# A change to a kernel

A Trainium2 kernel in Tile. Each change is traced through the code before it is run; then its result is given, and at the end why.

## The inputs

From the reference program:

~~~python
D_MODEL = 1024
BATCH = 1
SEQ = 128
DEPTH = 1
DEC_BATCH = 1
DEC_SEQ = 2048
PAST_LEN = 128
GRID_W = 64
N_MIXERS = 2
HGRN_EXPAND = 128
HGRN_HEADS = D_MODEL // HGRN_EXPAND
HGRN_DK = HGRN_EXPAND
HGRN_DV = D_MODEL // HGRN_HEADS
CHUNK = 32
N_HGRN = (DEPTH + N_MIXERS - 1) // N_MIXERS
N_CONV = DEPTH // N_MIXERS
CONV_W = 3
D_FF = 2816
N_MOD = 6
EPS = 1e-6
kernel_name = "hybrid_hgrn2_shortconv_dit_step"
_drawn_inputs = setup_inputs
def setup_inputs(seed: int = 0) -> dict:
    key = jax.random.key(seed)
    ks = jax.random.split(key, 22)
    hk = HGRN_HEADS * HGRN_DK
    hv = HGRN_HEADS * HGRN_DV
    def nrm(k, shape, scale):
        return jax.random.normal(k, shape, jnp.float32) * scale
    return {
        "x_prompt": nrm(ks[0], (BATCH, SEQ, D_MODEL), 1.0),
        "x_sample": nrm(ks[1], (DEC_BATCH, DEC_SEQ, D_MODEL), 1.0),
        "state_hgrn": nrm(ks[2], (DEC_BATCH, N_HGRN, 2, HGRN_HEADS, HGRN_DK, HGRN_DV), 0.5),
        "c": nrm(ks[3], (DEC_BATCH, D_MODEL), 1.0),
        "c_ctx": nrm(ks[4], (D_MODEL,), 1.0),
        "ada_w": nrm(ks[5], (DEPTH, D_MODEL, N_MOD * D_MODEL), 0.5 * D_MODEL ** -0.5),
        "ada_b": nrm(ks[6], (DEPTH, N_MOD * D_MODEL), 0.02),
        "norm_mix_w": 1.0 + nrm(ks[7], (DEPTH, D_MODEL), 0.05),
        "norm_ffn_w": 1.0 + nrm(ks[8], (DEPTH, D_MODEL), 0.05),
        "hgrn_w_in": nrm(ks[9], (N_HGRN, D_MODEL, 3 * hk + 2 * hv), D_MODEL ** -0.5),
        "hgrn_lower_bounds": nrm(ks[10], (2, N_HGRN + 1, hk), 0.1),
        "hgrn_gnorm_w": 1.0 + nrm(ks[11], (N_HGRN, HGRN_DV), 0.05),
        "hgrn_w_out": nrm(ks[12], (N_HGRN, hv, D_MODEL), hv ** -0.5),
        "sconv_w_in": nrm(ks[13], (N_CONV, D_MODEL, 3 * D_MODEL), D_MODEL ** -0.5),
        "sconv_conv_w": nrm(ks[14], (N_CONV, CONV_W, D_MODEL), CONV_W ** -0.5),
        "sconv_conv_b": nrm(ks[15], (N_CONV, D_MODEL), 0.01),
        "sconv_w_out": nrm(ks[16], (N_CONV, D_MODEL, D_MODEL), D_MODEL ** -0.5),
        "ffn_w_up": nrm(ks[17], (DEPTH, D_MODEL, 2 * D_FF), D_MODEL ** -0.5),
        "ffn_conv_w": nrm(ks[18], (DEPTH, CONV_W, D_FF), CONV_W ** -0.5),
        "ffn_conv_b": nrm(ks[19], (DEPTH, D_FF), 0.01),
        "ffn_w_down": nrm(ks[20], (DEPTH, D_FF, D_MODEL), D_FF ** -0.5),
        "final_norm_w": 1.0 + nrm(ks[21], (D_MODEL,), 0.05),
    }
def setup_inputs(seed=0):
    import zlib
    import numpy as np
    out = dict(_drawn_inputs(seed))
    spreads = {}
    factors = {'state_hgrn': 8.0, 'norm_ffn_w': 4.145, 'hgrn_gnorm_w': 5.545, 'ffn_conv_b': 26.512}
    for name, (base, spread) in spreads.items():
        noise = np.random.default_rng([zlib.crc32(name.encode()), seed]).standard_normal(out[name].shape)
        drawn = base * np.exp(spread * noise) if base else spread * noise
        out[name] = __import__('jax').numpy.asarray(drawn.astype(out[name].dtype))
    for name, factor in factors.items():
        out[name] = (out[name] * factor).astype(out[name].dtype)
    return out
~~~

## The kernel

This version passes the check below. Parts that the changes do not touch are left out, as marked.

~~~python
from contextlib import ExitStack
import concourse.bass as bass
import concourse.tile as tile
from concourse import mybir
from concourse.masks import make_identity
from concourse._compat import with_exitstack
F32 = mybir.dt.float32
F16 = mybir.dt.float16
U32 = mybir.dt.uint32
AF = mybir.ActivationFunctionType
ALU = mybir.AluOpType
PSUM = bass.MemoryType.PSUM
DRAM = bass.MemoryType.DRAM
P = 128
D = 1024
KT = D // P
HEADS = 8
NLAT = 2048
NCTX = 128
NTOK = NLAT + NCTX
NCB = 22
ROW = 64
# ... lines 23 to 25 left out
PIECES = [(0, 512), (512, 512), (1024, 512), (1536, 512), (2048, 128)]
CTX = 4
PV_ADAB = 0
PV_NM = 48
PV_NF = 56
PV_FW = 64
# ... lines 32 to 36 left out
PV_N = 209
# ... lines 38 to 53 left out
):
    nc = tc.nc
    V = nc.vector
    A = nc.scalar
    T = nc.tensor
    G = nc.gpsimd
    sb = ctx.enter_context(tc.tile_pool(name="sb", bufs=1))
    ps = ctx.enter_context(tc.tile_pool(name="ps", bufs=4, space=PSUM))
    dr = ctx.enter_context(tc.tile_pool(name="dr", bufs=1, space=DRAM))
    uid = [0]
    def tl(shape, dt, tag, bufs=1):
        uid[0] += 1
        return sb.tile(shape, dt, tag=tag, name=f"{tag}_{uid[0]}", bufs=bufs)
    def pt(shape, tag, dt=F32):
# ... lines 68 to 84 stand in the diff
    V.tensor_copy(I16, I32)
    ones = tl([P, P], F32, "ones")
    G.memset(ones, 1.0)
    mh = tl([P, 4], F32, "mh")
    G.memset(mh, -0.5)
    m32 = tl([P, 512], F32, "m32")
    G.memset(m32, 0.0)
    G.memset(m32.rearrange("p (b c) -> p b c", c=32)[:, :, 0:1], 1.0)
    mk = tl([P, 2, 64], F32, "mk")
    G.memset(mk, 1.0)
    for hf in range(2):
        sl = slice(64 * hf, 64 * hf + 64)
        G.affine_select(out=mk[sl, 0], in_=mk[sl, 0], compare_op=ALU.is_ge, fill=0.0,
                        base=0, pattern=[[1, 64]], channel_multiplier=-1)
        G.affine_select(out=mk[sl, 1], in_=mk[sl, 1], compare_op=ALU.is_ge, fill=0.0,
                        base=0, pattern=[[-1, 64]], channel_multiplier=1)
# ... lines 101 to 103 left out
    pv = tl([P, PV_N], F32, "pv")
    nc.sync.dma_start(pv, pvec)
    cst = tl([P, 2, KT], F32, "cst")
    lbx = tl([P, 2, 2, 8], F32, "lbx")
    lbv = pv[:, PV_LB : PV_LB + 32].rearrange("p (d i h) -> p d i h", d=2, i=2)
    lbm = tl([P, 2, 8], F32, "lbm")
    V.tensor_tensor(lbm, lbv[:, :, 0], lbv[:, :, 1], ALU.max)
    for i in range(2):
        V.tensor_tensor(lbx[:, :, i], lbv[:, :, i], lbm, ALU.subtract)
    A.activation(lbx, lbx, AF.Exp)
    V.tensor_tensor(lbm, lbx[:, :, 0], lbx[:, :, 1], ALU.add)
    V.reciprocal(lbm, lbm)
# ... lines 116 to 125 stand in the diff
    cws = tl([P, 66], F32, "cws")
    V.tensor_scalar_mul(cws, pv[:, PV_CW : PV_CW + 66], IWS)
    mod = tl([P, 48, 2], F32, "mod")
    def ada_add(j0, j1, acc):
        V.tensor_tensor(
            mod[:, j0:j1], acc,
            pv[:, PV_ADAB + j0 : PV_ADAB + j1].unsqueeze(2).to_broadcast([P, j1 - j0, 2]),
            ALU.add)
    def ada_first(chunk):
        pr = [pt([2, 512], "pj") for _ in range(2)]
        for k in range(KT):
            raw = rt([P, D], F32, "wp")
            nc.sync.dma_start(raw, ada01[chunk, k])
            for i in range(2):
                T.matmul(pr[i], cst[:, :, k], raw[:, i * 512 : (i + 1) * 512],
                         start=(k == 0), stop=(k == KT - 1))
        row = rt([2, D], F32, "wr")
        for i in range(2):
            A.activation(row[:, i * 512 : (i + 1) * 512], pr[i], AF.Copy)
        pc = pt([P, KT, 2], "sc")
        for k in range(KT):
            T.transpose(pc[:, k], row[:, k * P : (k + 1) * P], I32[:2, :2])
        ada_add(8 * chunk, 8 * chunk + 8, pc)
    def ada_one(j):
        raw = rt([P, D], F32, "wr")
        nc.sync.dma_start(raw, adaT[(j - 16) * P : (j - 15) * P, :])
        for s in range(2):
            junk = rt([P, D], F16, "og")
            V.scalar_tensor_tensor(junk, raw, 1.0, cs[s], ALU.mult, ALU.mult,
                                   accum_out=mod[:, j, s : s + 1])
    wmod = tl([P, 2, 8, 2], F32, "wmod")
    def norm_scale(i, col, chunk):
# ... lines 158 to 174 stand in the diff
        pr = pt([1, 512], "pj")
        for k in range(KT):
            sq = rt([P, 512], F32, tags[k % len(tags)])
            A.activation(sq[:, :n], xs[k][:, :n], AF.Square)
            T.matmul(pr[:, :n], ones[:, 0:1], sq[:, :n], start=(k == 0), stop=(k == KT - 1))
        row = rt([1, 512], F32, "og")
        A.activation(row[:, :n], pr[:, :n], AF.Copy)
        pss = pt([P, 4], "sc")
        for j in range(nb):
            T.matmul(pss[:, j : j + 1], row[:, j * P : (j + 1) * P], ones[0:1, 0:1],
                     start=True, stop=True)
        return pss
    def sumsq(xs, n, tags, eng):
        nb = n // P
        acc = rt([P, 512], F32, tags[2])
        A.activation(acc[:, :n], xs[0][:, :n], AF.Square)
        for k in range(1, KT):
            sq = rt([P, 512], F32, tags[k % 2])
            A.activation(sq[:, :n], xs[k][:, :n], AF.Square)
            eng.tensor_tensor(acc[:, :n], acc[:, :n], sq[:, :n], ALU.add)
        pss = pt([P, 4], "sc")
        for j in range(nb):
            T.matmul(pss[:, j : j + 1], acc[:, j * P : (j + 1) * P], ones[:, 0:1],
                     start=True, stop=True)
        return pss
    def modulated(xs, bc, n, i, chunk, s, alloc, ttag):
        hs = []
# ... lines 202 to 211 left out
    def load_w(src, dsthi, dstlo, scale=WS):
# ... lines 213 to 215 left out
        if isinstance(scale, float):
            A.activation(dsthi, r3, AF.Copy, scale=scale)
        else:
            A.activation(dsthi, r3, AF.Identity, scale=scale)
        V.scalar_tensor_tensor(dstlo, r3, scale, dsthi, ALU.mult, ALU.subtract)
    def mm3(out, whl, hhl, n, first, last):
        T.matmul(out, whl[0], hhl[:, 0, :n], start=first, stop=False)
        T.matmul(out, whl[0], hhl[:, 1, :n], start=False, stop=False)
        T.matmul(out, whl[1], hhl[:, 0, :n], start=False, stop=last)
    H = {}
    XS = {}
    def load_x(p):
        t0, n = PIECES[p]
# ... lines 229 to 267 stand in the diff
        return t.rearrange("p (b h c) -> p b h c", h=2, c=64)
    def qtr(t):
        return t.rearrange("p (b h g c) -> p b h g c", h=2, g=2, c=32)
    PC = {}
    spill = {}
    WT = {}
    def head_weights(hd):
        wq = []
        for i in range(3):
            w = rt([P, 2, KT, P], F16, "wp")
            load_w(w_in[hd, i], w[:, 0], w[:, 1])
            wq.append(w)
        wvg = [rt([P, KT, 2 * P], F16, "wp") for _ in range(2)]
        for i in range(2):
# ... lines 282 to 288 stand in the diff
        small = n != 512
        wq, wvg = WT[hd]
        st = PC.setdefault((hd, p), {})
        for i in ((0, 1), (2,))[part]:
            pj = pt([P, 512], "pj")
            for k in range(KT):
                mm3(pj[:, :n], (wq[i][:, 0, k], wq[i][:, 1, k]), hp[k], n, k == 0, k == KT - 1)
# ... lines 296 to 305 stand in the diff
        sg = tl([P, n], F32, "sgc", 2) if small else rt([P, 512], F32, "sg")
        for j0 in range(0, nb, 2):
            m = min(2, nb - j0)
            pj = pt([P, 2, 2, P], "pj")
            for jj in range(m):
                tok = slice((j0 + jj) * P, (j0 + jj + 1) * P)
                o = pj[:, :, jj, :]
                for k in range(KT):
                    T.matmul(o, hp[k][:, 0, tok], wvg[0][:, k], start=(k == 0), stop=False)
                    T.matmul(o, hp[k][:, 0, tok], wvg[1][:, k], start=False, stop=False)
                    T.matmul(o, hp[k][:, 1, tok], wvg[0][:, k], start=False, stop=(k == KT - 1))
            A.activation(vt[:, j0 * P : (j0 + m) * P].rearrange("p (b c) -> p b c", c=P),
                         pj[:, 0, :m], AF.Copy, scale=IWS)
            A.activation(sg[:, j0 * P : (j0 + m) * P].rearrange("p (b c) -> p b c", c=P),
# ... lines 320 to 344 stand in the diff
        D32 = W5[:, :, :, :, last]
        rD = tl([P, 2, 2, 2, 1], F32, "rD", 2)
        Dh = tl([P, 2, 2, 1], F32, "Dh", 2)
# ... lines 348 to 375 stand in the diff
        st = PC[hd, p]
        c = slice(u * nt, (u + 1) * nt)
        if u == 0:
            if p != CTX:
                st["op"] = rt([P, 512], F32, "op")
# ... lines 381 to 411 stand in the diff
                    cc_ = slice(j * P + 64 * hf, j * P + 64 * hf + 64)
# ... lines 413 to 466 stand in the diff
        n = nb * P
# ... lines 468 to 481 stand in the diff
                                   ALU.mult, ALU.mult)
        o16 = rt([P, 2, 512], F16, "o16")
        A.activation(o16[:, 0, :n], og[:, :n], AF.Copy)
        V.tensor_tensor(o16[:, 1, :n], og[:, :n], o16[:, 0, :n], ALU.subtract)
        st["o16"] = o16
    def turn(hd, p):
        nb = PIECES[p][1] // P
        n = nb * P
        o16 = PC[hd, p]["o16"]
        pT = pt([P, 2, 512], "sc", F16)
        for i in range(2):
            for j in range(nb):
                c = slice(j * P, (j + 1) * P)
                T.transpose(pT[:, i, c], o16[:, i, c], I16)
        oT = rt([P, 2, 512], F16, "oT")
        A.activation(oT[:, :, :n], pT[:, :, :n], AF.Copy)
        sp = dr.tile([P, 2, n], F16, tag=f"sp{hd}_{p}", name=f"sp{hd}_{p}")
        nc.sync.dma_start(sp, oT[:, :, :n])
        spill[hd, p] = sp
    def back(hd, p):
        st = PC[hd, p]
        if p == CTX - 1:
            SB = rt([P, 4, P], F32, "SB")
            nc.sync.dma_start(SB[:, 3], state[1, hd])
            st["SB"] = SB
        SB, op, kvb, qb, D128 = st["SB"], st["op"], st["kvb"], st["qb"], st["D128b"]
        if p > 0:
            SBn = rt([P, 4, P], F32, "SB")
            PC[hd, p - 1]["SB"] = SBn
        for j in range(3, -1, -1):
            dst = SB[:, j - 1] if j > 0 else (SBn[:, 3] if p > 0 else None)
# ... lines 513 to 568 stand in the diff
    for i, chunk in enumerate((2, 5)):
        V.tensor_scalar_mul(g64[:, i], mod[:, 8 * chunk : 8 * chunk + 8], IWS)
    wo = []
    for m in range(KT):
        w = rt([P, 2, KT, P], F16, "wp")
        load_w(w_out[m], w[:, 0], w[:, 1], gw64)
        wo.append(w)
    X = {}
# ... lines 577 to 593 stand in the diff
        t0, n = PIECES[p]
        X[p] = []
        for m in range(KT):
            x = tl([P, 512], F32, "H", 32) if n == 512 else tl([P, n], F32, "Hc", 8)
            nc.sync.dma_start(x, xT[m * P : (m + 1) * P, t0 : t0 + n])
            X[p].append(x)
    def project(p, heads, ms=range(KT)):
        n = PIECES[p][1]
        s = int(p == CTX)
        for m in ms:
            pj = pt([P, 512], "pj")
            for k in heads:
                mm3(pj[:, :n], (wo[m][:, 0, k], wo[m][:, 1, k]), OG[p, k], n,
                    k == heads[0], k == heads[-1])
            x = X[p][m]
# ... lines 609 to 664 stand in the diff
        cbias = pv[:, PV_CB + cb : PV_CB + cb + 1]
        pa = pt([P, 512], "pj")
        pg = pt([P, 512], "pj")
        for pp, w in ((pa, wa), (pg, wg)):
            for k in range(KT):
# ... lines 670 to 676 stand in the diff
                               ALU.mult, ALU.add)
        V.scalar_tensor_tensor(y3[:, :, : row - 1], a3[:, :, 1:], w2, y3[:, :, : row - 1],
                               ALU.mult, ALU.add)
        A.activation(y[:, :n], y[:, :n], AF.Silu)
        V.scalar_tensor_tensor(y[:, :n], pg[:, :n], IWS, y[:, :n], ALU.mult, ALU.mult)
        u = rt([P, 2, 512], F16, utag)
# ... lines 683 to 688 stand in the diff
            wa = rt([P, 2, KT, P], F16, "wp")
            load_w(w_up[cb, 0], wa[:, 0], wa[:, 1])
            wg = rt([P, 2, KT, P], F16, "wp")
            load_w(w_up[cb, 1], wg[:, 0], wg[:, 1])
            ws.append((wa, wg))
        wd = []
        for cb in (c2, c2 + 1):
# ... lines 696 to 714 stand in the diff
    from concourse.bass_utils import run_bass_kernel_spmd as run
    g = {k: np.asarray(v) for k, v in inputs.items()}
    f = np.ascontiguousarray
    def cols(a):
        return a.reshape(-1, P).T
    xT = f(np.concatenate([g["x_sample"][0], g["x_prompt"][0]], axis=0).T)
    ada01 = f(g["ada_w"][0][:, : 2 * D].reshape(KT, P, 2, D).transpose(2, 0, 1, 3))
    adaT = f(g["ada_w"][0][:, 2 * D :].T)
    cc = f(np.concatenate([g["c"], g["c_ctx"][None]], axis=0))
# ... lines 724 to 733 left out
    state = f(g["state_hgrn"][0, 0])
# ... lines 735 to 738 left out
    args = {k: nc.dram_tensor(k, a.shape, mybir.dt.from_np(a.dtype), kind="ExternalInput").ap()
            for k, a in arrays.items()}
    for k, shape in outs.items():
        args[k] = nc.dram_tensor(k, shape, F32, kind="ExternalOutput").ap()
# ... lines 743 to 747 left out
~~~

## The check

Each version is built for the chip and then run in the instruction-level simulator with its race detector on. The run must end, and the outputs must be finite and agree with the reference within bounds. A version can fail by a data race, a semaphore race, a deadlock, NaN or inf, wrong values, a read of memory that it has not written, or a refusal by the build. The simulator fills memory that was never written with NaN and refuses most reads of bytes that still belong to an earlier tile. Tile gives a tile its slot at its first write; tiles of one tag take their slots in the order in which the code first writes them, while other ready work may be reordered; a deadlock over slots is found when the kernel is built. The race detector takes semaphore waits and drains, with what follows from them, as order. Queue order serves between TensorE's matmuls and transposes, except in the row-tile case below; on another engine it does not order a compute instruction's write after an earlier compute instruction's read, whatever the distance. It also counts as data races, when nothing orders them, two engines on one PSUM bank and 32-partition quadrant, reads included; two matmuls from different row tiles of one tiling mode into one bank and quadrant; and two Pool instructions in which different Q7 cores both read or both write the same 16 partitions, the cores being counted from each operand's start partition. A wait on an engine's compute instruction covers its earlier compute instructions. Most reads of SBUF or PSUM bytes last written under another tensor's name are refused, padding included.

## Change 1, to the kernel above

~~~diff
--- before.py
+++ after.py
@@ -68,17 +68,29 @@
         uid[0] += 1
         return ps.tile(shape, dt, tag=tag, name=f"{tag}_{uid[0]}", bufs=4)
     BUFS = {
-        "q": 2, "f": 4, "v": 2, "k": 1, "W": 1, "V": 1, "qh": 1, "kh": 1, "ks": 1, "kT": 1,
+        "q": 2, "f": 2, "v": 2, "k": 1, "W": 1, "V": 1, "qh": 1, "kh": 1, "kT": 1,
         "SB": 2, "og": 1, "o16": 1, "oT": 1,
         "op": 5, "qb": 4, "kvb": 4, "sg": 5,
-        "qi": 2, "qx": 1, "kx": 1, "Am": 2, "SF": 3,
+        "q3": 2, "k3": 1, "qx": 1, "Am": 2, "SF": 3,
         "wp": 8, "wr": 2,
     }
     def rt(shape, dt, tag):
         return tl(shape, dt, tag, BUFS[tag])
-    EV = ["q", "q", "f", "f", "f", "f", "v", "v"]
-    OD = ["k", "W", "V", "qh", "kh", "ks", "kT", "op"]
     LV = ["op", "qb", "kvb", "sg"]
+    def eight(group, shape, dt):
+        if group == "lv":
+            return lambda k: rt(shape, dt, LV[k % 4])
+        tags = {"even": ["q", "q", "v", "v", "f", None, "f", None],
+                "odd": ["k", "W", "V", "qh", "kh", "kT", "k3", "op"]}[group]
+        pair = []
+        def get(k):
+            if tags[k] is None:
+                return pair[-1][:, 1]
+            if tags[k] == "f":
+                pair.append(rt([P, 2] + shape[1:], dt, "f"))
+                return pair[-1][:, 0]
+            return rt(shape, dt, tags[k])
+        return get
     I32 = tl([P, P], F32, "I32")
     make_identity(nc, I32)
     I16 = tl([P, P], F16, "I16")
@@ -116,10 +128,8 @@
     V.tensor_tensor(lbm, lbm, lbx[:, :, 0], ALU.mult)
     c0 = tl([P, 2, 8], F32, "c0")
     c1 = tl([P, 2, 8], F32, "c1")
-    c1n = tl([P, 2, 8], F32, "c1n")
     V.tensor_scalar(c0, lbm, 0.5, 0.5, ALU.mult, ALU.add)
     V.tensor_scalar(c1, lbm, -0.5, 0.5, ALU.mult, ALU.add)
-    V.tensor_scalar(c1n, lbm, 0.5, -0.5, ALU.mult, ALU.add)
     A.activation(cst, pv[:, PV_C : PV_C + 16].rearrange("p (s k) -> p s k", s=2), AF.Silu)
     gw64 = tl([P, 1], F32, "gw64")
     V.tensor_scalar_mul(gw64, pv[:, PV_GN : PV_GN + 1], WS)
@@ -158,17 +168,18 @@
         V.scalar_tensor_tensor(
             wmod[:, i], mod[:, 8 * chunk : 8 * chunk + 8], 1.0,
             pv[:, col : col + 8].unsqueeze(2).to_broadcast([P, 8, 2]), ALU.add, ALU.mult)
-    def rstd_bc(pss, n):
+    def rstd_bc(pss, n, tag):
         nb = n // P
         r = tl([P, 4], F32, "rs", 2)
         V.tensor_scalar(r[:, :nb], pss[:, :nb], 1.0 / D, EPS, ALU.mult, ALU.add)
         r2 = tl([P, 4], F32, "rs2", 2)
         G.tensor_tensor(r2[:, :nb], r[:, :nb], mh[:, :nb], ALU.pow)
+        dg = rt([P, 4, P], F32, tag)
+        V.tensor_tensor(dg[:, :nb], I32.unsqueeze(1).to_broadcast([P, nb, P]),
+                        r2[:, :nb].unsqueeze(2).to_broadcast([P, nb, P]), ALU.mult)
         bc = pt([P, 512], "sc")
         for j in range(nb):
-            dg = tl([P, P], F32, "dg", 1)
-            V.tensor_scalar_mul(dg, I32, r2[:, j : j + 1])
-            T.matmul(bc[:, j * P : (j + 1) * P], ones, dg, start=True, stop=True)
+            T.matmul(bc[:, j * P : (j + 1) * P], ones, dg[:, j], start=True, stop=True)
         return bc
     def sumsq_pe(xs, n, tags):
         nb = n // P
@@ -229,39 +240,23 @@
         XS[p] = []
         if p == CTX:
             xc = rt([P, KT, n], F32, "wr")
+            get = lambda k: xc[:, k]
+        else:
+            get = eight(("even", "odd", "lv", "lv")[p], [P, 512], F32)
         for k in range(KT):
-            if p == CTX:
-                x = xc[:, k]
-            else:
-                x = rt([P, 512], F32, (EV, OD, LV + LV, LV + LV)[p][k])
+            x = get(k)
             nc.sync.dma_start(x[:, :n], xT[k * P : (k + 1) * P, t0 : t0 + n])
             XS[p].append(x)
     def norm1(p, pss):
         n = PIECES[p][1]
-        bc = rstd_bc(pss, n)
+        bc = rstd_bc(pss, n, "o16")
         def alloc(k):
             if n == 512:
                 return tl([P, 2, 512], F16, "H", 32)
             return tl([P, 2, n], F16, "Hc", 8)
         H[p] = modulated(XS[p], bc, n, 0, 0, int(p == CTX), alloc, ["SB"])
     SQ = ["o16", "oT", "og", "SB"]
-    load_x(0)
-    ps0 = sumsq_pe(XS[0], 512, SQ)
-    ada_first(1)
-    ada_first(0)
-    norm_scale(0, PV_NM, 1)
-    load_x(1)
-    norm1(0, ps0)
     SQ3 = ["o16", "oT", "og"]
-    norm1(1, sumsq(XS[1], 512, SQ3, V))
-    load_x(2)
-    load_x(CTX)
-    cs = []
-    for s in range(2):
-        t = rt([P, D], F32, "wp")
-        nc.sync.dma_start(t, cc[s : s + 1, :].partition_broadcast(P))
-        A.activation(t, t, AF.Silu)
-        cs.append(t)
     def blk(t):
         return t.rearrange("p (b h c) -> p b h c", h=2, c=32)
     def half(t):
@@ -282,7 +277,7 @@
             load_w(w_in[hd, 3 + i], wvg[0][:, :, i * P : (i + 1) * P],
                    wvg[1][:, :, i * P : (i + 1) * P])
         WT[hd] = (wq, wvg)
-    def project_in(hd, p, part):
+    def project_in(hd, p, part, mid=()):
         t0, n = PIECES[p]
         nb = n // P
         hp = H[p]
@@ -296,10 +291,15 @@
             if i == 0:
                 st["q"] = tl([P, n], F32, "qc", 1) if small else rt([P, 512], F32, "q")
                 A.activation(st["q"], pj[:, :n], AF.Silu, scale=IWS)
+                run(mid)
             else:
-                ft = tl([P, n], F32, "fc", 2) if small else rt([P, 512], F32, "f")
+                d = i - 1
+                if d == 0:
+                    st["f"] = tl([P, 2, n], F32, "fc", 1) if small else rt([P, 2, 512], F32, "f")
+                ft = st["f"][:, d]
                 A.activation(ft, pj[:, :n], AF.Tanh, scale=0.5 * IWS)
-                st["f", i - 1] = ft
+                A.activation(ft, ft, AF.Identity, bias=c0[:, d, hd : hd + 1],
+                             scale=c1[:, d, hd : hd + 1])
         if part == 0:
             return
         vt = tl([P, n], F32, "vc", 1) if small else rt([P, 512], F32, "v")
@@ -320,25 +320,20 @@
                          pj[:, 1, :m], AF.Silu, scale=IWS)
         st["v"] = vt
         st["sg"] = sg
-    def direction(hd, nb, d, qt, th, tiles):
+    def direction(nb, d, qt, f, k_, W, Vs, qh, kh, D128):
         n = nb * P
         a = d
         b = 1 - d
-        k_, W, Vs, qh, kh, ks, qi, qx, kx, D128 = tiles
-        V.tensor_scalar(k_, th, c1n[:, d, hd : hd + 1], c1[:, d, hd : hd + 1],
-                        ALU.mult, ALU.add)
-        V.tensor_scalar(th, th, c1[:, d, hd : hd + 1], c0[:, d, hd : hd + 1],
-                        ALU.mult, ALU.add)
         if d == 0:
-            V.tensor_tensor_scan(W, m32[:, :n], th, 1.0, ALU.max, ALU.mult)
+            V.tensor_tensor_scan(W, m32[:, :n], f, 1.0, ALU.max, ALU.mult)
             V.memset(Vs[:, n - 1 : n], 1.0)
-            V.tensor_tensor_scan(Vs[:, : n - 1][:, ::-1], th[:, 1:n][:, ::-1],
+            V.tensor_tensor_scan(Vs[:, : n - 1][:, ::-1], f[:, 1:n][:, ::-1],
                                  m32[:, 1:n], 1.0, ALU.mult, ALU.max)
             last = 31
         else:
-            V.tensor_tensor_scan(W[:, ::-1], m32[:, :n], th[:, ::-1], 1.0, ALU.max, ALU.mult)
+            V.tensor_tensor_scan(W[:, ::-1], m32[:, :n], f[:, ::-1], 1.0, ALU.max, ALU.mult)
             V.memset(Vs[:, 0:1], 1.0)
-            V.tensor_tensor_scan(Vs[:, 1:n], th[:, : n - 1], m32[:, 1:n], 1.0,
+            V.tensor_tensor_scan(Vs[:, 1:n], f[:, : n - 1], m32[:, 1:n], 1.0,
                                  ALU.mult, ALU.max)
             last = 0
         W5 = qtr(W)
@@ -348,28 +343,10 @@
         V.reciprocal(rD[:, :nb, :, :, 0], D32)
         V.tensor_tensor(Dh[:, :nb, :, 0], D32[:, :, :, 0], D32[:, :, :, 1], ALU.mult)
         V.tensor_tensor(D128, Dh[:, :nb, 0], Dh[:, :nb, 1], ALU.mult)
-        ha, hb = a, b
-        q5, k5, V5 = qtr(qt), qtr(k_), qtr(Vs)
-        qh5, kh5 = qtr(qh), qtr(kh)
-        qi5, ks5 = qtr(qi), qtr(ks)
-        qx4 = qx.rearrange("p b (g c) -> p b g c", g=2)
-        kx4 = kx.rearrange("p b (g c) -> p b g c", g=2)
-        def bc32(t, h, g):
-            return t[:, :nb, h, g].to_broadcast([P, nb, 32])
-        DW = W5[:, :, :, :, last : last + 1]
         V.tensor_tensor(blk(qh)[:, :, b], blk(qt)[:, :, b], blk(W)[:, :, b], ALU.mult)
         V.tensor_tensor(blk(kh)[:, :, a], blk(k_)[:, :, a], blk(Vs)[:, :, a], ALU.mult)
-        for h, dst in ((ha, qi5[:, :, ha]), (hb, qx4)):
-            V.tensor_tensor(dst[:, :, a], q5[:, :, h, a], W5[:, :, h, a], ALU.mult)
-            V.tensor_tensor(dst[:, :, b], qh5[:, :, h, b], bc32(DW, h, a), ALU.mult)
-            V.tensor_tensor(qh5[:, :, h, a], dst[:, :, a], bc32(rD, h, a), ALU.mult)
-        for h, dst in ((hb, ks5[:, :, hb]), (ha, kx4)):
-            V.tensor_tensor(dst[:, :, b], k5[:, :, h, b], V5[:, :, h, b], ALU.mult)
-            V.tensor_tensor(dst[:, :, a], kh5[:, :, h, a], bc32(DW, h, b), ALU.mult)
-            V.tensor_tensor(kh5[:, :, h, b], dst[:, :, b], bc32(rD, h, b), ALU.mult)
-        V.tensor_tensor(half(qi)[:, :, hb], qx, Dh[:, :nb, ha].to_broadcast([P, nb, 64]), ALU.mult)
-        V.tensor_tensor(half(ks)[:, :, ha], kx, Dh[:, :nb, hb].to_broadcast([P, nb, 64]), ALU.mult)
-    def unit(hd, p, u):
+        return W5, W5[:, :, :, :, last : last + 1], rD, Dh
+    def unit1(hd, p, u):
         t0, n = PIECES[p]
         nb = min(2, n // P)
         nt = nb * P
@@ -381,31 +358,59 @@
                 st["qb"] = rt([P, 512], F32, "qb")
                 st["kvb"] = rt([P, 512], F32, "kvb")
             else:
-                st["op"] = tl([P, n], F32, "opc", 2)
-                st["qb"] = rt([P, 256], F32, "qi")
+                st["op"] = tl([P, n], F32, "opc", 1)
+                st["qb"] = tl([P, n], F32, "qbc", 1)
             st["D128b"] = tl([P, 4, 1], F32, "D128b", 6)
-        if p == 0 and u == 0:
-            S0 = rt([P, 2, P], F32, "SF")
-            nc.sync.dma_start(S0[:, 0], state[0, hd])
-            st["SF"] = S0
-        vt = st["v"][:, c]
         k_ = rt([P, 2, 256], F32, "k")
         W = rt([P, 2, 256], F32, "W")
         Vs = rt([P, 2, 256], F32, "V")
         qh = rt([P, 2, 256], F32, "qh")
         kh = rt([P, 2, 256], F32, "kh")
-        ks = rt([P, 2, 256], F32, "ks")
-        qx = rt([P, 2, 2, 64], F32, "qx")
-        kx = rt([P, 2, 2, 64], F32, "kx")
-        qif = rt([P, 256], F32, "qi")
-        D128f = tl([P, 2, 1], F32, "D128f", 2)
+        q3 = rt([P, 2, 3, 64], F32, "q3")
+        k3 = rt([P, 2, 2, 3, 64], F32, "k3")
+        qx = rt([P, 2, 64], F32, "qx")
+        D128f = tl([P, 2, 1], F32, "D128f", 3)
+        st["u", u] = {"q3": q3, "D128f": D128f}
+        qt = st["q"][:, c]
+        f = st["f"][:, :, c]
+        V.tensor_scalar(k_[:, :, :nt], f, -1.0, 1.0, ALU.mult, ALU.add)
+        for d in range(2):
+            a = d
+            b = 1 - d
+            ha, hb = a, b
+            D128 = D128f[:, :nb] if d == 0 else st["D128b"][:, u * nb : (u + 1) * nb]
+            kd, Wd, Vd, qhd, khd = (t[:, d, :nt] for t in (k_, W, Vs, qh, kh))
+            W5, DW, rD, Dh = direction(nb, d, qt, f[:, d], kd, Wd, Vd, qhd, khd, D128)
+            q5, k5, V5, qh5, kh5 = qtr(qt), qtr(kd), qtr(Vd), qtr(qhd), qtr(khd)
+            kk = k3[:, d, :nb].rearrange("p b h (g c) -> p b h g c", g=2)
+            k64 = kk[:, :, 2:0:-1] if d == 0 else kk[:, :, 1::-1]
+            def bc32(t, g):
+                return t[:, :nb, :, g].to_broadcast([P, nb, 2, 32])
+            V.tensor_tensor(k64[:, :, :, b], k5[:, :, :, b], V5[:, :, :, b], ALU.mult)
+            V.tensor_tensor(k64[:, :, :, a], kh5[:, :, :, a], bc32(DW, b), ALU.mult)
+            V.tensor_tensor(kh5[:, :, :, b], k64[:, :, :, b], bc32(rD, b), ALU.mult)
+            V.tensor_tensor(k3[:, d, :nb, 2 * d], k3[:, d, :nb, 2 - 2 * d],
+                            Dh[:, :nb, hb].to_broadcast([P, nb, 64]), ALU.mult)
+            if d == 0:
+                q64 = q3[:, :nb].rearrange("p b h (g c) -> p b h g c", g=2)[:, :, 1::-1]
+                V.tensor_tensor(q64[:, :, :, a], q5[:, :, :, a], W5[:, :, :, a], ALU.mult)
+                V.tensor_tensor(q64[:, :, :, b], qh5[:, :, :, b], bc32(DW, a), ALU.mult)
+                V.tensor_tensor(qh5[:, :, :, a], q64[:, :, :, a], bc32(rD, a), ALU.mult)
+                V.tensor_tensor(q3[:, :nb, 2], q3[:, :nb, 0],
+                                Dh[:, :nb, ha].to_broadcast([P, nb, 64]), ALU.mult)
+            else:
+                qb = st["qb"][:, c]
+                qb5 = qtr(qb)
+                qx4 = qx[:, :nb].rearrange("p b (g c) -> p b g c", g=2)
+                for h, dst in ((ha, qb5[:, :, ha]), (hb, qx4)):
+                    V.tensor_tensor(dst[:, :, a], q5[:, :, h, a], W5[:, :, h, a], ALU.mult)
+                    V.tensor_tensor(dst[:, :, b], qh5[:, :, h, b],
+                                    DW[:, :, h, a].to_broadcast([P, nb, 32]), ALU.mult)
+                    V.tensor_tensor(qh5[:, :, h, a], dst[:, :, a],
+                                    rD[:, :nb, h, a].to_broadcast([P, nb, 32]), ALU.mult)
+                V.tensor_tensor(half(qb)[:, :, hb], qx[:, :nb],
+                                Dh[:, :nb, ha].to_broadcast([P, nb, 64]), ALU.mult)
         tsc = pt([P, 3, 2, 64], "sc")
-        for d in range(2):
-            qi = qif[:, :nt] if d == 0 else st["qb"][:, c]
-            D128 = D128f[:, :nb] if d == 0 else st["D128b"][:, u * nb : (u + 1) * nb]
-            direction(hd, nb, d, st["q"][:, c], st["f", d][:, c],
-                      (k_[:, d, :nt], W[:, d, :nt], Vs[:, d, :nt], qh[:, d, :nt], kh[:, d, :nt],
-                       ks[:, d, :nt], qi, qx[:, d, :nb], kx[:, d, :nb], D128))
         for d in range(2):
             for j in range(nb):
                 for hf in range(2):
@@ -413,54 +418,75 @@
                     T.matmul(tsc[64 * hf : 64 * hf + 64, d, j], kh[:, d, cc_], qh[:, d, cc_],
                              start=True, stop=True)
         for j in range(nb):
-            for d in range(2):
-                T.matmul(tsc[64 * d : 64 * d + 64, 2, j], kx[:, d, j], qx[:, d, j],
-                         start=True, stop=True)
+            T.matmul(tsc[0:64, 2, j], k3[:, 0, j, 2], q3[:, j, 0], start=True, stop=True)
+            T.matmul(tsc[64:128, 2, j], k3[:, 1, j, 0], qx[:, j], start=True, stop=True)
         pk = pt([P, 2, 256], "sc")
         for d in range(2):
             for j in range(nb):
-                cc_ = slice(j * P, (j + 1) * P)
-                T.transpose(pk[:, d, cc_], ks[:, d, cc_], I32)
+                ks = k3[:, d, j, d : d + 2].rearrange("p h c -> p (h c)")
+                T.transpose(pk[:, d, j * P : (j + 1) * P], ks, I32)
         V.copy_predicated(sel[:, :, :nb], mku.unsqueeze(2).to_broadcast([P, 2, nb, 64]),
                           tsc[:, :2, :nb])
-        Am = rt([P, 2, 2, 64], F32, "Am")
+        Am = tl([P, 1, 2, 64], F32, "Amc") if nb == 1 else rt([P, 2, 2, 64], F32, "Am")
         for hf in range(2):
             sl = slice(64 * hf, 64 * hf + 64)
             V.tensor_tensor(Am[sl, :nb, hf], sel[sl, 0, :nb], sel[sl, 1, :nb], ALU.add)
             A.activation(Am[sl, :nb, 1 - hf], tsc[sl, 2, :nb], AF.Copy)
-        kT = rt([P, 2, 256], F32, "kT")
+        kT = tl([P, 2, nt], F32, "kTc") if nb == 1 else rt([P, 2, 256], F32, "kT")
         A.activation(kT[:, :, :nt], pk[:, :, :nt], AF.Copy)
+        st["u", u].update(Am=Am, kT=kT)
+    def unit2(hd, p, u):
+        t0, n = PIECES[p]
+        nb = min(2, n // P)
+        nt = nb * P
+        st = PC[hd, p]
+        un = st["u", u]
+        c = slice(u * nt, (u + 1) * nt)
+        if p == 0 and u == 0:
+            S0 = rt([P, 2, P], F32, "SF")
+            nc.sync.dma_start(S0[:, 0], state[0, hd])
+            st["SF"] = S0
+        vt = st["v"][:, c]
         pkv = pt([P, 2, 256], "sc")
         for d in range(2):
             for j in range(nb):
                 cc_ = slice(j * P, (j + 1) * P)
-                T.matmul(pkv[:, d, cc_], kT[:, d, cc_], vt[:, cc_], start=True, stop=True)
+                T.matmul(pkv[:, d, cc_], un["kT"][:, d, cc_], vt[:, cc_], start=True, stop=True)
         if p == CTX:
             so = tl([P, 2, P], F32, "so", 1)
             A.activation(so, pkv[:, :, :P], AF.Copy)
             nc.sync.dma_start(st_out[:, hd].rearrange("d p c -> p d c"), so)
-        else:
-            A.activation(st["kvb"][:, c], pkv[:, 1], AF.Copy)
-            SF = st["SF"]
-            fin = p == CTX - 1 and u == 1
-            if not fin:
-                Sn = rt([P, 2, P], F32, "SF")
-                if u == 0:
-                    st["SF"] = Sn
-                else:
-                    PC[hd, p + 1]["SF"] = Sn
-            V.scalar_tensor_tensor(SF[:, 1], SF[:, 0], D128f[:, 0], pkv[:, 0, :P],
+            return
+        A.activation(st["kvb"][:, c], pkv[:, 1], AF.Copy)
+        SF = un["SF"] = st["SF"]
+        D128f = un["D128f"]
+        fin = p == CTX - 1 and u == 1
+        if not fin:
+            Sn = rt([P, 2, P], F32, "SF")
+            if u == 0:
+                st["SF"] = Sn
+            else:
+                PC[hd, p + 1]["SF"] = Sn
+        V.scalar_tensor_tensor(SF[:, 1], SF[:, 0], D128f[:, 0], pkv[:, 0, :P], ALU.mult, ALU.add)
+        if not fin:
+            V.scalar_tensor_tensor(Sn[:, 0], SF[:, 1], D128f[:, 1], pkv[:, 0, P:],
                                    ALU.mult, ALU.add)
-            if not fin:
-                V.scalar_tensor_tensor(Sn[:, 0], SF[:, 1], D128f[:, 1], pkv[:, 0, P:],
-                                       ALU.mult, ALU.add)
+    def unit3(hd, p, u):
+        t0, n = PIECES[p]
+        nb = min(2, n // P)
+        nt = nb * P
+        st = PC[hd, p]
+        un = st["u", u]
+        c = slice(u * nt, (u + 1) * nt)
+        vt = st["v"][:, c]
         po = pt([P, 256], "sc")
         for j in range(nb):
             cc_ = slice(j * P, (j + 1) * P)
-            T.matmul(po[:, cc_], Am[:, j].rearrange("p h c -> p (h c)"), vt[:, cc_],
+            T.matmul(po[:, cc_], un["Am"][:, j].rearrange("p h c -> p (h c)"), vt[:, cc_],
                      start=True, stop=(p == CTX))
             if p != CTX:
-                T.matmul(po[:, cc_], qif[:, cc_], SF[:, j], start=False, stop=True)
+                T.matmul(po[:, cc_], un["q3"][:, j, 1:3].rearrange("p h c -> p (h c)"), un["SF"][:, j],
+                         start=False, stop=True)
         A.activation(st["op"][:, c], po[:, :nt], AF.Copy)
     def norm_gate(hd, p):
         nb = PIECES[p][1] // P
@@ -468,14 +494,14 @@
         st = PC[hd, p]
         op, sg = st["op"], st["sg"]
         ss = tl([P, 4], F32, "ss", 2)
+        og = rt([P, 512], F32, "og")
         for j in range(nb):
-            jk = tl([P, P], F32, "jk", 1)
-            A.activation(jk, op[:, j * P : (j + 1) * P], AF.Square, accum_out=ss[:, j : j + 1])
+            c = slice(j * P, (j + 1) * P)
+            A.activation(og[:, c], op[:, c], AF.Square, accum_out=ss[:, j : j + 1])
         r = tl([P, 4], F32, "rs", 2)
         V.tensor_scalar(r[:, :nb], ss[:, :nb], 1.0 / P, EPS, ALU.mult, ALU.add)
         r2 = tl([P, 4], F32, "rs2", 2)
         G.tensor_tensor(r2[:, :nb], r[:, :nb], mh[:, :nb], ALU.pow)
-        og = rt([P, 512], F32, "og")
         for j in range(nb):
             c = slice(j * P, (j + 1) * P)
             V.scalar_tensor_tensor(og[:, c], op[:, c], r2[:, j : j + 1], sg[:, c],
@@ -513,56 +539,88 @@
             if dst is not None:
                 V.scalar_tensor_tensor(dst, SB[:, j], D128[:, j], kvb[:, j * P : (j + 1) * P],
                                        ALU.mult, ALU.add)
+    def back_out(hd, p):
+        st = PC[hd, p]
+        op, qb, SB = st["op"], st["qb"], st["SB"]
         po = pt([P, 512], "sc")
         for j in range(3, -1, -1):
             c = slice(j * P, (j + 1) * P)
             T.matmul(po[:, c], qb[:, c], SB[:, j], start=True, stop=True)
         V.tensor_tensor(op, po, op, ALU.add)
         norm_gate(hd, p)
-    def steps(hd):
-        pv_ = hd - 1
-        U = lambda h, p, u: (lambda: unit(h, p, u))
-        B = lambda h, p: (lambda: back(h, p))
-        N = lambda h, p: (lambda: norm_gate(h, p))
-        TU = lambda h, p: (lambda: turn(h, p))
-        out = {
-            (0, 0): [U(pv_, 3, 0)],
-            (0, 1): [U(pv_, 3, 1), U(pv_, CTX, 0)],
-            (1, 0): [B(pv_, 3), U(hd, 0, 0)],
-            (1, 1): [TU(pv_, 3), B(pv_, 2), U(hd, 0, 1)],
-            (2, 0): [TU(pv_, 2), B(pv_, 1), U(hd, 1, 0)],
-            (2, 1): [TU(pv_, 1), B(pv_, 0), U(hd, 1, 1)],
-            (3, 0): [TU(pv_, 0), N(pv_, CTX), U(hd, 2, 0)],
-            (3, 1): [TU(pv_, CTX), U(hd, 2, 1)],
-        }
-        if hd == 0:
-            for key in ((0, 0), (0, 1)):
-                out[key] = []
-            for key in ((1, 0), (1, 1), (2, 0), (2, 1), (3, 0), (3, 1)):
-                out[key] = out[key][-1:]
-        return out
+    def scan_steps(hd):
+        u1 = lambda p, u: (unit1, hd, p, u)
+        u2 = lambda p, u: (unit2, hd, p, u)
+        u3 = lambda p, u: (unit3, hd, p, u)
+        bk = lambda p: (back, hd, p)
+        bo = lambda p: (back_out, hd, p)
+        tu = lambda p: (turn, hd, p)
+        return [
+            ([], []),
+            ([], []),
+            ([], [u1(0, 0)]),
+            ([u2(0, 0)], [u1(0, 1)]),
+            ([u3(0, 0), u2(0, 1)], [u1(1, 0)]),
+            ([u3(0, 1), u2(1, 0)], [u1(1, 1)]),
+            ([u3(1, 0), u2(1, 1)], [u1(2, 0)]),
+            ([u3(1, 1), u2(2, 0)], [u1(2, 1)]),
+            ([u3(2, 0), u2(2, 1)], [u1(3, 0)]),
+            ([u3(2, 1), u2(3, 0)], [u1(3, 1)]),
+            ([u3(3, 0), u2(3, 1), bk(3)], [bo(3)], [u1(CTX, 0)]),
+            ([u3(3, 1), u2(CTX, 0), bk(2)], []),
+            ([u3(CTX, 0), tu(3), bo(2), bk(1)], []),
+            ([tu(2), bo(1), bk(0)], []),
+            ([tu(1), bo(0)], []),
+            ([tu(0)], [(norm_gate, hd, CTX)]),
+            ([tu(CTX)], []),
+        ]
+    NSEG = 8
+    before, mid, after = {}, {}, {}
+    for hd in range(HEADS):
+        for i, (x, *y, z) in enumerate(scan_steps(hd)):
+            before.setdefault(hd * NSEG + i, []).extend(x)
+            mid.setdefault(hd * NSEG + i, []).extend(y[0] if y else [])
+            after.setdefault(hd * NSEG + i, []).extend(z)
+    def run(items):
+        for f, *args in items:
+            f(*args)
     nada = [16]
+    load_x(0)
+    ps0 = sumsq_pe(XS[0], 512, SQ3 + ["SB"])
+    ada_first(1)
+    ada_first(0)
+    norm_scale(0, PV_NM, 1)
+    load_x(1)
+    norm1(0, ps0)
     head_weights(0)
+    norm1(1, sumsq(XS[1], 512, SQ3, V))
+    load_x(2)
+    load_x(CTX)
+    cs = []
+    for s in range(2):
+        t = rt([P, D], F32, "wp")
+        nc.sync.dma_start(t, cc[s : s + 1, :].partition_broadcast(P))
+        A.activation(t, t, AF.Silu)
+        cs.append(t)
     for hd in range(HEADS):
-        after = steps(hd)
         for p in range(CTX):
             if hd == 0 and p > 0:
                 norm1(p + 1, sumsq(XS[p + 1], PIECES[p + 1][1], SQ3, V))
                 if p == 1:
                     load_x(3)
             for part in range(2):
-                project_in(hd, p, part)
-                if (p, part) == (3, 0) and hd + 1 < HEADS:
-                    pass
-                for f in after[p, part]:
-                    f()
+                i = hd * NSEG + 2 * p + part
+                run(before[i])
+                project_in(hd, p, part, mid.get(i, []))
+                if (p, part) == (3, 1):
+                    project_in(hd, CTX, 0)
+                    project_in(hd, CTX, 1)
+                    if hd + 1 < HEADS:
+                        head_weights(hd + 1)
+                run(after[i])
                 if hd > 0 and nada[0] < 48:
                     ada_one(nada[0])
                     nada[0] += 1
-        project_in(hd, CTX, 0)
-        project_in(hd, CTX, 1)
-        if hd + 1 < HEADS:
-            head_weights(hd + 1)
     ada_add(16, 48, mod[:, 16:48])
     norm_scale(1, PV_NF, 4)
     g64 = tl([P, 2, 8, 2], F32, "g64")
@@ -577,17 +635,19 @@
     H2 = {}
     OG = {}
     hc = []
-    def load_og(p, heads, tags):
+    def load_og(p, heads, group):
         n = PIECES[p][1]
+        if p == CTX:
+            ogc = rt([P, HEADS, 2, n], F16, "wr")
+            get = lambda k: ogc[:, k]
+        elif group is None:
+            get = lambda k: tl([P, 2, 512], F16, "H", 32)
+        elif len(heads) == 1:
+            get = lambda k: rt([P, 2, 512], F16, group)
+        else:
+            get = eight(group, [P, 2, 512], F16)
         for k in heads:
-            if p == CTX:
-                if k == 0:
-                    OG[p, -1] = rt([P, HEADS, 2, n], F16, "wr")
-                t = OG[p, -1][:, k]
-            elif tags is None:
-                t = tl([P, 2, 512], F16, "H", 32)
-            else:
-                t = rt([P, 2, 512], F16, tags[k])
+            t = get(k)
             nc.sync.dma_start(t, spill[k, p])
             OG[p, k] = t
     def load_res(p):
@@ -609,56 +669,54 @@
             V.scalar_tensor_tensor(x, pj[:, :n], g64[:, 0, m, s : s + 1], x, ALU.mult, ALU.add)
     EARLY = list(range(HEADS - 1))
     LATE = [HEADS - 1]
-    hd = HEADS - 1
-    tail = [
-        lambda: unit(hd, 3, 0),
-        lambda: (unit(hd, 3, 1), unit(hd, CTX, 0)),
-        lambda: back(hd, 3),
-        lambda: (turn(hd, 3), back(hd, 2)),
-        lambda: (turn(hd, 2), back(hd, 1)),
-        lambda: (turn(hd, 1), back(hd, 0)),
-        lambda: (turn(hd, 0), norm_gate(hd, CTX)),
-        lambda: turn(hd, CTX),
-    ]
+    step = HEADS * NSEG
     for p in (0, 1):
         load_og(p, EARLY, None)
         load_res(p)
         for i in range(4):
-            project(p, EARLY, (2 * i, 2 * i + 1))
-            tail[4 * p + i]()
-    def norm2(p):
+            run(before.get(step, []))
+            project(p, EARLY, (2 * i,))
+            run(mid.get(step, []))
+            project(p, EARLY, (2 * i + 1,))
+            run(after.get(step, []))
+            step += 1
+    run(before.get(step, []))
+    def norm2(p, tags=SQ3, dtag="o16"):
         n = PIECES[p][1]
         s = int(p == CTX)
-        bc = rstd_bc(sumsq(X[p], n, ["og", "o16", "oT"], G), n)
-        def alloc(k):
-            if p < 2:
-                return rt([P, 2, 512], F16, LV[k % 4])
-            if p < CTX:
-                return rt([P, 2, 512], F16, (EV if p == 2 else OD)[k])
-            if k % 2 == 0:
-                hc.append(rt([P, 2, 2, n], F16, "qi" if k < 4 else "Am"))
-            return hc[-1][:, k % 2]
+        bc = rstd_bc(sumsq(X[p], n, tags, V), n, dtag)
+        if p < CTX:
+            alloc = eight(("lv", "lv", "even", "odd")[p], [P, 2, 512], F16)
+        else:
+            hs = [rt([P, 2, 2, n], F16, t) for t in ("q3", "q3", "Am", "Am")]
+            alloc = lambda k: hs[k // 2][:, k % 2]
         H2[p] = modulated(X[p], bc, n, 1, 3, s, alloc, ["SB"])
-    for p in range(len(PIECES)):
-        if p < 2:
-            load_og(p, LATE, EV if p == 0 else OD)
-            project(p, LATE)
-        else:
-            load_og(p, EARLY + LATE, EV if p == 2 else OD)
-            load_res(p)
-            project(p, EARLY + LATE)
-        norm2(p)
-    def final_norm(p):
-        t0, n = PIECES[p]
-        bc = rstd_bc(sumsq(X[p], n, ["op", "qb", "kvb"], G), n)
+    for p in (0, 1):
+        load_og(p, LATE, ("q", "k")[p])
+        project(p, LATE)
+    load_og(2, EARLY + LATE, "even")
+    load_res(2)
+    project(2, EARLY + LATE)
+    norm2(0)
+    load_og(3, EARLY + LATE, "odd")
+    load_res(3)
+    project(3, EARLY + LATE)
+    norm2(1)
+    load_og(CTX, EARLY + LATE, None)
+    load_res(CTX)
+    project(CTX, EARLY + LATE)
+    norm2(2)
+    def final_norm(p, c, n):
+        t0 = PIECES[p][0] + c
+        xs = [x[:, c : c + n] for x in X[p]]
+        bc = rstd_bc(sumsq(xs, n, ["op", "qb", "kvb"], V), n, "qb")
         for m in range(KT):
             y = rt([P, 512], F32, LV[m % 4])
-            V.scalar_tensor_tensor(y[:, :n], X[p][m], pv[:, PV_FW + m : PV_FW + m + 1],
+            V.scalar_tensor_tensor(y[:, :n], xs[m], pv[:, PV_FW + m : PV_FW + m + 1],
                                    bc[:, :n], ALU.mult, ALU.mult)
             nc.sync.dma_start(yT[m * P : (m + 1) * P, t0 : t0 + n], y[:, :n])
-    def up(cb, p, wa, wg, utag):
-        n = PIECES[p][1]
-        hp = H2[p]
+    def up(cb, p, c, n, wa, wg, utag):
+        hp = [h[:, :, c : c + n] for h in H2[p]]
         w0 = cws[:, cb : cb + 1]
         w1 = cws[:, 22 + cb : 23 + cb]
         w2 = cws[:, 44 + cb : 45 + cb]
@@ -670,7 +728,7 @@
                 mm3(pp[:, :n], (w[:, 0, k], w[:, 1, k]), hp[k], n, k == 0, k == KT - 1)
         y = rt([P, 512], F32, "SB")
         A.activation(y[:, :n], pa[:, :n], AF.Identity, bias=cbias, scale=w1)
-        row = ROW if n == 512 else n
+        row = ROW if p != CTX else n
         y3 = y[:, :n].rearrange("p (r c) -> p r c", c=row)
         a3 = pa[:, :n].rearrange("p (r c) -> p r c", c=row)
         V.scalar_tensor_tensor(y3[:, :, 1:], a3[:, :, : row - 1], w0, y3[:, :, 1:],
@@ -683,6 +741,16 @@
         A.activation(u[:, 0, :n], y[:, :n], AF.Copy)
         V.tensor_tensor(u[:, 1, :n], y[:, :n], u[:, 0, :n], ALU.subtract)
         return u
+    def down(wd, us, p, c, n):
+        s = int(p == CTX)
+        for m in range(KT):
+            pd = pt([P, 512], "sc")
+            for i in range(2):
+                mm3(pd[:, :n], (wd[i][:, 0, m], wd[i][:, 1, m]), us[i], n, i == 0, i == 1)
+            x = X[p][m][:, c : c + n]
+            V.scalar_tensor_tensor(x, pd[:, :n], g64[:, 1, m, s : s + 1], x, ALU.mult, ALU.add)
+    late = []
+    num = 0
     for c2 in range(0, NCB, 2):
         ws = []
         for cb in (c2, c2 + 1):
@@ -696,19 +764,25 @@
             w = rt([P, 2, KT, P], F16, "wp")
             load_w(w_down[cb], w[:, 0], w[:, 1])
             wd.append(w)
-        for p, (t0, n) in enumerate(PIECES):
-            s = int(p == CTX)
-            us = [up(c2 + i, p, ws[i][0], ws[i][1], (("o16", "oT"), ("og", "sg"))[i][p % 2])
-                  for i in range(2)]
-            for m in range(KT):
-                pd = pt([P, 512], "sc")
-                for i in range(2):
-                    mm3(pd[:, :n], (wd[i][:, 0, m], wd[i][:, 1, m]), us[i], n, i == 0, i == 1)
-                x = X[p][m]
-                V.scalar_tensor_tensor(x, pd[:, :n], g64[:, 1, m, s : s + 1], x,
-                                       ALU.mult, ALU.add)
+        if c2 < NCB - 2:
+            order = [(p, 0, n) for p, (t0, n) in enumerate(PIECES)]
+        else:
+            order = [(0, 0, 512), (1, 0, 512), (2, 0, 512), (CTX, 0, NCTX), (3, 0, 256),
+                     (3, 256, 256)]
+        for p, c, n in order:
+            us = [up(c2, p, c, n, ws[0][0], ws[0][1], ("o16", "oT")[num % 2])]
+            for f in late:
+                f()
+            late = []
+            us.append(up(c2 + 1, p, c, n, ws[1][0], ws[1][1], ("og", "sg")[num % 2]))
+            num += 1
+            if c2 == 0 and p < 2:
+                norm2(p + 3, (("oT", "o16")[p], "SB", "sg"), "og")
+            late.append(lambda wd=wd, us=us, p=p, c=c, n=n: down(wd, us, p, c, n))
             if c2 == NCB - 2:
-                final_norm(p)
+                late.append(lambda p=p, c=c, n=n: final_norm(p, c, n))
+    for f in late:
+        f()
 def kernel(**inputs):
     import numpy as np
     import concourse.bacc as bacc
~~~

### Trace

1. The hunks, in the diff's order.
- BUFS: "f" goes to 2 wider slots, "ks", "qi" and "kx" go, and "q3" x2 and "k3" x1 arrive. `eight` replaces EV/OD.
- `c1n` goes. `rstd_bc` takes a tag for one `dg` of [P,4,P].
- `load_x` and `norm1` follow, and the prologue moves down.
- `project_in` gains `mid`; both directions' f share one tile, made affine on ScalarE.
- `unit` splits into `unit1/2/3`, with q and k copies in 3-slot tiles.
- `norm_gate` squares into "og". `back` splits off `back_out`. `scan_steps` fills before/mid/after.
- `load_og`, the tail and `norm2` are rescheduled, with `norm2(3)` and `norm2(CTX)` inside the FFN loop.
- `up` and `down` take column ranges, and `down` is deferred through `late`.

2. Does `eight` fit its slots? "even" gives q, q, v, v, f[0], f[1], f[0], f[1]. An f pair is [P,2,512] F32, or [P,2,2,512] F16, 4096 bytes either way. "odd" puts 2048 bytes in "k3", whose slot is 2*2*3*64*4 = 3072. Both fit.

3. Do the 3-slot copies hold the right halves? For d=0, `kk[:, :, 2:0:-1]` sends half 0 to slot 2 and half 1 to slot 1; slot 0 is slot 2 times Dh[hb=1]. `k3[:, d, j, d : d + 2]` is then slots 0 and 1, halves in order. For d=1, `1::-1` sends half 0 to slot 1 and half 1 to slot 0; slot 2 is slot 0 times Dh[hb=0], and ks is slots 1 and 2. q3 sends half 0 to slot 1 and half 1 to slot 0, and scales slot 0 into slot 2. The cross matmuls take k3 slot 2 with q3 slot 0, and k3 slot 0 with qx. Those match the old kx and qx. Every slot read is written first. The gate is now f = c0 + c1*tanh and k = 1 - f, algebraically the old expression.

4. Is `mid` lost on odd segments? `run(mid)` sits under `i == 0`, which only part 0 reaches. `for i, (x, *y, z)` makes y non-empty only for step 10, and hd*8+10 is even. Step 15 has two lists, so `norm_gate` falls in `after`. Nothing is lost.

5. Slots across heads, where step 10 of hd is segment 2 of hd+1.
- q and f: q(0) at 0, q(1) at 2, and q(2) at 4 after u1(0,1) at 3. The last, q(3) at 6, follows u1(1,1) at 5.
- v: v2 at 5 follows u3(0,1) in before[5].
- kT, one slot: u2(0,0) precedes u1(0,1) at 3.
- q3: u1(CTX) and the next head's u1(0,0) both fall in after[10], while (3,1) waits for u3 at 11. CTX's q3 is read only inside unit1, since unit3 skips it at CTX, so its slot frees.
- SB: bo(3) comes before bk(2), bo(2) before bk(1), bo(1) before bk(0).
- o16: tu(3) precedes bo(2) at 12, and the later turns alternate likewise.
- SF peaks at two of its three slots.

These close.

6. Space in bytes. The rotating tags plus H and Hc come to 198144. The printed constants and single tiles add about 13,300 bytes, and `sel` an estimated 1024. The total is about 212,500 against the roughly 208 KiB (212992) that the Trainium skill's SBUF page gives. Lines 101 to 103 are left out, so the last few hundred bytes cannot be settled. The change itself adds about 1 KiB net. No refusal is shown.

7. Tail order: segments 64 to 71 run in the two `project` loops, and `run(before.get(step, []))` at 72 does tu(CTX) before `load_og(..., LATE)` loads head 7. Thus `spill` is filled first. `norm2(0)` and `norm2(1)` both take "lv", two slots each from op, qb, kvb and sg. After them sg has 1 of its 5 slots free, and these H2 tiles live through the whole FFN.

8. FFN loop, c2=0, first trip (p=0, num=0). `us` is `up(..., ("o16", "oT")[0])`, so o16, then `late` is empty, then `up(..., ("og", "sg")[0])`, so og. Each tag has one slot ("og": 1, "o16": 1). Their only reader outside `up` is `down(0)`, which is appended to `late` after the `norm2` call and emitted on the next trip.

9. What does `norm2(p + 3, (("oT", "o16")[p], "SB", "sg"), "og")` need at p=0? sumsq takes acc in sg (the fifth slot), sq in oT and SB, then pss in "sc". All are free. Then `rstd_bc(..., "og")` does `dg = rt([P, 4, P], F32, tag)` with tag "og", first written by `V.tensor_tensor(dg[:, :nb], ...)`. Does a free og slot exist? The one slot holds us[1] of p=0, whose last reads are the matmuls of `down(0)`. So dg's first write waits for `down(0)`.

10. Can `down(0)` run ahead, since other ready work may be reordered? Its `pd = pt([P, 512], "sc")` is a tile of tag "sc". `bc = pt([P, 512], "sc")` in `rstd_bc` comes earlier in the code, and tiles of one tag get their first writes in code order. bc's first write is `T.matmul(bc..., ones, dg[:, j], ...)`, which needs dg. The chain is dg waits for og's release, the release waits for `down(0)`, `down(0)` waits for pd, pd comes after bc, and bc waits for dg. That is a closed cycle. Four "sc" slots do not help, because the order rather than the count blocks it.

11. Second trip, for completeness (p=1, num=1): us takes oT and sg. The sumsq accumulator of `norm2(4)` is `tags[2]`, "sg"; H2[0] and H2[1] hold four slots and us[1] the fifth. The accumulator waits for `down(1)`, whose pd follows pss in "sc". A second cycle of the same kind stands there.

12. Remaining places. The last pair's order splits piece 3 into 256-column halves: 256 is a multiple of ROW, so `row = ROW` for p != CTX keeps the convolution rows whole. `final_norm` follows each `down` in `late`.

13. Weighing: the scan arithmetic and the head pipeline close. The tight space total is possible but not shown to overflow. The slot cycle at the first FFN piece holds on every schedule that keeps tag order, and it is met when the kernel is built. The forecast is a deadlock over the single "og" slot.

Verdict before the run: it deadlocks (chance of passing: 5 in 100).

### Result

The version deadlocked.

~~~text
DeadlockException: Deadlock detected!
Tile wp_3057_18418 (needed by I-18421, InstActivation from kernel.py::228) is waiting for a slot of tag 'wp' of pool 'sb' (bufs=8); all of that tag's slots are held by wp_2915_17384, wp_2917_17389, wp_2919_17394, wp_2921_17399, wp_2923_17404, wp_2925_17409, wp_3053_18408, wp_3055_18413.
Tile wr_3062_18429 (needed by I-18430, InstDMACopy from kernel.py::225) is waiting for a slot of tag 'wr' of pool 'sb' (bufs=2); all of that tag's slots are held by wr_3058_18419, wr_3060_18424.
Tile o16_2982_17798 (needed by I-17799, InstActivation from kernel.py::204) is waiting for a slot of tag 'o16' of pool 'sb' (bufs=1); all of that tag's slots are held by o16_2930_17470.
Tile og_2946_17564 (needed by I-17565, InstTensorTensor from kernel.py::178) is waiting for a slot of tag 'og' of pool 'sb' (bufs=1); all of that tag's slots are held by og_2934_17529.
Tile pj_3005_17862 (needed by I-17864, InstMatmult from kernel.py::233) is waiting for a slot of tag 'pj' of pool 'ps' (bufs=4); all of that tag's slots are held by pj_2964_17611, pj_2965_17612, pj_2976_17734, pj_2977_17735.
If the tiles on a line above must be live at the same time, raise bufs= for their tag or give some of them another tag.
  line 817, in kernel: with tile.TileContext(nc) as tc:
~~~

## Trying a fix

Steps 8 to 11 found it: og_2946, `dg` of `norm2(3)`, waits for og_2934, held for `down(0)`; o16_2982 is `norm2(CTX)`'s square. `norm2` must run after the `late` downs but before the second `up`, leaving "og" and sg's fifth slot free on both trips.

~~~diff
--- before.py
+++ after.py
@@ -775,8 +775,8 @@
                 f()
             late = []
+            if c2 == 0 and p < 2:
+                norm2(p + 3, (("oT", "o16")[p], "SB", "sg"), "og")
             us.append(up(c2 + 1, p, c, n, ws[1][0], ws[1][1], ("og", "sg")[num % 2]))
             num += 1
-            if c2 == 0 and p < 2:
-                norm2(p + 3, (("oT", "o16")[p], "SB", "sg"), "og")
             late.append(lambda wd=wd, us=us, p=p, c=c, n=n: down(wd, us, p, c, n))
             if c2 == NCB - 2:
~~~

At p=0 only o16 holds a `u`; at p=1 only oT does, since `down(0)` comes first. Every norm tag then frees before the second `up`. The "wp" tag peaks at 8: six new weights plus two old `wd`. Last-pair `final_norm` calls follow the ups that free H2. No tile is added. The risks left are the tight space total and a value fault or race that the deadlock hid. Chance of passing: 85 in 100.

The patched version read memory that it had not written, or went out of bounds.

~~~text
RuntimeError: Attempt to read data for sbuf tensor op_422_2181 (id: 361) accessed memory that's potentially conflicting with
  - op_175_716 (line 66, id: 162)
~~~

### A second try, on top of the first

The first fault is gone: the build ended and the run began, and another fault that the deadlock hid now shows. The message says that a read of op_422_2181 met bytes last written as op_175_716, so part of an "op" tile was read before its own write. `back_out` reads all 512 columns in `V.tensor_tensor(op, po, op, ALU.add)`. Each `unit3` writes 256 of them. Step 10 of `scan_steps` runs `u3(3, 0)` in before and `bo(3)` in mid, but `u3(3, 1)` stands only in step 11. Columns 256 to 511 are therefore unwritten at `bo(3)`. The change's schedule set this off. The other `bo` entries and `norm_gate` at CTX follow all their `u3`. A repair must emit `u3(3, 1)` after `u2(3, 1)` and before `bo(3)`; placing it in mid keeps `bo(3)` between the projections.

~~~diff
--- before.py
+++ after.py
@@ -567,6 +567,6 @@
             ([u3(2, 0), u2(2, 1)], [u1(3, 0)]),
             ([u3(2, 1), u2(3, 0)], [u1(3, 1)]),
-            ([u3(3, 0), u2(3, 1), bk(3)], [bo(3)], [u1(CTX, 0)]),
-            ([u3(3, 1), u2(CTX, 0), bk(2)], []),
+            ([u3(3, 0), u2(3, 1), bk(3)], [u3(3, 1), bo(3)], [u1(CTX, 0)]),
+            ([u2(CTX, 0), bk(2)], []),
             ([u3(CTX, 0), tu(3), bo(2), bk(1)], []),
             ([tu(2), bo(1), bk(0)], []),
~~~

Both halves of "op" are now written before `bo(3)`. `u2(3, 1)` in before[10] supplies SF, while Am and q3 come from after[9]. Moving `u3(3, 1)` earlier only frees v, Am, q3 and SF sooner, and `bo(3)` still precedes `bk(2)`, so two SB slots suffice. No tile is added. The remaining risk is another value fault or race later in the run. Chance of passing: 82 in 100.

The patched version passed the check.

The run confirms both moves together. Neither was passed alone, and the patched version was not run on a chip. The patch cures both faults and keeps the change. It gives up having the second `up` ahead of `norm2`, and `u3(3, 1)` outside `mid`. Moving `bo(3)` to step 11 instead was not tried: the next head's `u1(0, 0)` in after[10] would then ask for a fifth "qb" tile while all four slots are still held. Try 1's "must run" is too strong: other tags for `norm2` would break the cycle. Its "follow the ups that free H2" fails for columns 0 to 255 of piece 3.

## Why change 1 failed

Two rules decide the case. The first is stated with the check: tiles of one tag are first written in code order. A tile may therefore not wait for a slot that only later code frees, when that later code must first write a tile of a tag on which the waiting work also stands earlier. Before the change `dg` had a tag of its own, each `norm2` ran before the FFN loop, and each `down` followed its own two `up` calls at once.

The second rule concerns data. Tile orders a read after the writes that precede it in the code. A write emitted later only waits for that read, so it cannot supply the bytes. Every half of `op` must be written in code before `back_out` reads all of it. The old `steps` kept this: `unit(pv_, 3, 1)` stood at (0, 1) and `back(pv_, 3)` at (1, 0). Splitting `unit` put the write of `op` into `unit3`, one step too late for piece 3.

On a chip. The build stops while the instructions are being ordered, so no program exists and nothing reaches a chip.

The trace in hindsight. Steps 8 to 10 decided the build failure and name the true cycle. Step 6's 198144 recounts correctly. The patched version leaves the slot sizes alone and passes, which settles step 6's open space doubt.

Step 11's second cycle holds by the code, but no run showed it alone. The patched version removes it too: `norm2(4)` now takes "sg" before the second `up` of that trip does.

Step 5 weighs `bo(3)` only against `bk(2)`, for slots, and not against `u3(3, 1)`, for data. Step 13 is false in "the head pipeline close". The trace missed that second fault, and the run after the first try showed it.

To carry over. When work is deferred to a later trip, list the tiles it keeps alive, and check that no tile written in between needs a slot that only the deferred work frees, be it a tag's single slot or the last free one of several, while a tile of the deferred work shares a tag, later in code order, with what depends on it. When one routine is split over steps, check also that each reader of a whole tile comes after every part that writes it.
